# A change to a kernel

A Trainium2 kernel in raw Bass. Each change is traced through the code before it is run; then its result is given, and at the end why.

## The inputs

From the reference program:

~~~python
D_MODEL = 1024
BATCH = 1
SEQ = 512
DEPTH = 2
CHUNK = 64
N_MIXERS = 4
RMS_EPS = 1e-6
A_HEADS = 16
A_HEAD_DIM = D_MODEL // A_HEADS
A_WIDTH = A_HEADS * A_HEAD_DIM
A_LEFT_CHUNKS = 8
A_BAND = (A_LEFT_CHUNKS + 1) * CHUNK
A_MAX_REL = 256
A_REL_SIZE = (CHUNK - 1) + A_MAX_REL + 1
SG_FF = 6 * D_MODEL
SG_HALF = SG_FF // 2
SG_GROUPS = 8
SG_WINDOW = 128
GLA_HEADS = 4
GLA_KEY_WIDTH = D_MODEL // 2
GLA_VALUE_WIDTH = D_MODEL
GLA_DK = GLA_KEY_WIDTH // GLA_HEADS
GLA_DV = GLA_VALUE_WIDTH // GLA_HEADS
GLA_GATE_RANK = 16
GLA_TAU = 16.0
GLA_IN_WIDTH = 2 * GLA_KEY_WIDTH + 2 * GLA_VALUE_WIDTH + GLA_GATE_RANK
SB_HEADS = 16
SB_HEAD_DIM = D_MODEL // SB_HEADS
SB_WIDTH = SB_HEADS * SB_HEAD_DIM
SB_BLOCK = 128
FFN_HIDDEN = 4 * D_MODEL
DEPTH_2 = 1
ATTN_WIDTH = 512
N_HEADS = 8
HEAD_DIM = 64
N_KV_GROUPS = 2
HEADS_PER_GROUP = N_HEADS // N_KV_GROUPS
KV_WIDTH = N_KV_GROUPS * HEAD_DIM
CMP_LEN = 32
CMP_STRIDE = 16
CMP_HIDDEN = 256
SEL_BLOCK = 64
SEL_TOPN = 16
def setup_inputs(seed=0):
    out = dict(first_inputs(seed))
    for name, value in second_inputs(seed + 1).items():
        if name != "x":
            out[name + "_2"] = value
    return out
def setup_inputs(seed=0):
    import zlib
    import numpy as np
    out = dict(_drawn_inputs(seed))
    spreads = {}
    factors = {'norm_mix': 3.529,
     'a_q_gain': 8.0,
     'a_k_gain': 8.0,
     'a_rel_bias': 3.118,
     'b_v_gain': 6.637,
     'b_b_s': 5.618,
     'b_ada_2': 8.0,
     'norm_g_2': 8.0,
     'q_norm_g_2': 8.0,
     'k_cmp_norm_g_2': 21.679,
     'k_slc_norm_g_2': 8.0,
     'k_win_norm_g_2': 8.0,
     'cmp_pos_k_2': 8.0,
     'cmp_pos_v_2': 8.0,
     'cmp_w1_k_2': 6.278,
     'cmp_w2_k_2': 6.613,
     'ssm_a_re_2': 64.0,
     'ssm_a_im_2': 64.0,
     'ssm_log_dt_2': 64.0,
     'ssm_b_re_2': 64.0,
     'ssm_b_im_2': 64.0,
     'ssm_c_re_2': 64.0,
     'ssm_c_im_2': 64.0,
     'glu_w_2': 3.521,
     'glu_b_2': 200.0}
    for name, (base, spread) in spreads.items():
        noise = np.random.default_rng([zlib.crc32(name.encode()), seed]).standard_normal(out[name].shape)
        drawn = base * np.exp(spread * noise) if base else spread * noise
        out[name] = __import__('jax').numpy.asarray(drawn.astype(out[name].dtype))
    for name, factor in factors.items():
        out[name] = (out[name] * factor).astype(out[name].dtype)
    return out
~~~

## The kernel

This version passes the check below. Parts that the changes do not touch are left out, as marked.

~~~python
import concourse.bass as bass
from concourse import mybir
from concourse.alu_op_type import AluOpType as ALU
from contextlib import ExitStack
import math
F32 = mybir.dt.float32
F32R = mybir.dt.float32r
ACT = mybir.ActivationFunctionType
AX = mybir.AxisListType
P = 128
T = 512
D = 1024
KT = D // P
TT = T // P
HT = T // 2
SLAB = 2048
# ... lines 17 to 45 left out
ADA_QKV = 16
ADA_FFN = (4, (1, 2, 4, 5)), (6, (0, 1, 2, 3, 4, 5))
ADA_BV = 0, 4, 4, 5, 4, 4
# ... lines 49 to 54 stand in the diff
G_ALL, CH, ST, L = 32, 16, 64, 8
NCH = T // L
GB = 8
# ... lines 58 to 61 left out
TAB = dict(Hc=GB * TAPS * CH, Hs=GB * TAPS * CH, Gt=GB * 2 * P, Er=GB * NCH, Ei=GB * NCH, r8=GB)
TAB_W = sum(TAB.values())
def program(nc, I, out, tab_d, tz_d):
    ctx = ExitStack()
    with ctx:
        sems = {}
        def sem(name):
            if name not in sems:
                sems[name] = ctx.enter_context(nc.semaphore(name))
            return sems[name]
        def sb(name, shape, dt=F32):
            return ctx.enter_context(nc.sbuf_tensor(name, shape, dt))
        ARENA = nc.sbuf_base + 31 & ~31
        placed = [0]
        def at(name, offset, shape, dt=F32):
            size = 4 * math.prod(shape[1:])
            assert ARENA + offset + size <= nc.sbuf_usable_end, (name, offset, size)
            return nc.alloc_sbuf_tensor_at(name, shape, dt, offset=ARENA + offset)
        def seq(name, shape, dt=F32):
            o = placed[0]
            placed[0] += 4 * math.prod(shape[1:]) + 31 & ~31
            return at(name, o, shape, dt)
        K = 1024
        placed[0] = 109 * K
        xT = seq("xT", [P, KT, T])
        h_hi = seq("h_hi", [P, KT, T], F32R)
        h_lo = seq("h_lo", [P, KT, T], F32R)
        assert placed[0] == 157 * K
        w_raw = seq("w_raw", [P, 2, SLAB])
        w_hi = seq("w_hi", [P, SLAB], F32R), seq("w_hi1", [P, SLAB], F32R)
        w_lo = seq("w_lo", [P, SLAB], F32R), seq("w_lo1", [P, SLAB], F32R)
# ... lines 93 to 97 left out
        ident = seq("ident", [P, P])
        ones = seq("ones", [P, P])
        eps = seq("eps", [P, 1])
        rstd = seq("rstd", [P, 32])
# ... lines 102 to 110 stand in the diff
        ada_first = [at(f"ada_first{k}", (44 + 8 * k if k < 6 else 8 * (k - 6)) * K, [P, 2, D]) for k in range(KT)]
        pre0 = at("pre0", 16 * K, [P, KT // 2, T])
        sq7 = at("sq7", 36 * K, [P, T])
# ... lines 114 to 116 left out
        pre = [at(f"pre{n + 1}", o, [P, KT // 2, HT]) for n, o in enumerate(PRE_AT)]
# ... lines 118 to 121 left out
        a_qT = at("a_qT", 0, [P, A_HEADS // 2, T])
        a_kT = at("a_kT", 16 * K, [P, A_HEADS // 2, T])
        a_v = at("a_v", 32 * K, [P, TT, D])
# ... lines 125 to 133 stand in the diff
        b_ws = at("b_ws", 80 * K, [P, SG_GROUPS, P])
        b_bs = at("b_bs", 84 * K, [P, SG_GROUPS, P])
# ... lines 136 to 194 left out
        PAR = ["xr", "th", "kk", "r1", "sn", "cs", "h2", "nr", "d2", "fr", "fs", "t1", "t2", "t3", "er", "ei"]
        par = {x: seq("s5_" + x, [P, GB]) for x in PAR}
# ... lines 197 to 210 left out
        def parts(tile, sizes):
            o, cut = 0, {}
# ... lines 213 to 216 left out
        def tables(tile):
            cut = parts(tile, TAB)
# ... lines 219 to 235 left out
        ps = [ctx.enter_context(nc.psum_tensor(f"ps{b}", [P, 512], F32)) for b in range(8)]
        block = ctx.enter_context(nc.Block())
        class Count:
# ... lines 239 to 243 left out
            def add(self, name, n=1):
                self.at[name] = self.at.get(name, 0) + n
                return self(name)
            def base(self, name):
                return self.at.get(name, 0)
            def loop(self, eng, turns, turn):
# ... lines 250 to 253 left out
                for name, n in self.at.items():
# ... lines 255 to 257 left out
        def ps_of(c):
            return ps[c.base("bank") % 8]
        def wait(eng, name, value):
# ... lines 261 to 269 stand in the diff
            def use(self, s):
                return self.starts.index(s) if s in self.starts else None
            def copy(self, s):
# ... lines 273 to 282 stand in the diff
        CMP_SCALE = {step + 4: i for step, (i, part) in CMP_STEPS.items() if part == 0}
        OUT_STEPS = {16 * i + 22: i for i in range(4)}
# ... lines 285 to 294 stand in the diff
                sp.dma_start(xT[:, 2 * i:2 * i + 2, :], I["xT"][:, 2 * i:2 * i + 2, :]).then_inc(sem(f"x_in{i}"), 16)
            for name, tile in (("ident", ident), ("norm_g", norm_g), ("mod_b", mod_b), ("aqk_g", aqk_g), ("bv_g", bv_g)):
                sp.dma_start(tile[:], I[name]).then_inc(sem("consts_in"), 16)
            for k in range(KT):
                for part in range(2):
                    sp.dma_start(ada_first[k][:, part, :], I["ada"][KT * part + k]).then_inc(sem(f"pair_in{k}"), 16)
                if k in (1, 3):
                    sp.dma_start(w_raw[:, k // 2, :], I["slabs"][k // 2]).then_inc(sem(f"raw_in{k // 2}"), 16)
            with sp.Fori(1, S_HQ // 2) as i:
                for s in range(2):
                    sp.wait_ge(sem("lo_done"), i * 2 + (s - 1))
                    sp.dma_start(w_raw[:, s, :], I["slabs"][i * 2 + s]).then_inc(sem(f"raw_in{s}"), 16)
            for n, slab in enumerate(H_SLABS):
                sp.wait_ge(sem("lo_done"), S_HQ + n - 1)
# ... lines 309 to 335 left out
                    gp.wait_ge(sem("s_done"), 2 * TT * (h // 2 - 1))
                gp.dma_start(a_bias[:, h % 4, :], I["a_bias"][h]).then_inc(sem(f"bias_in{h % 4}"), 16)
# ... lines 338 to 360 left out
            gp.wait_ge(sem("slab_used"), S_FFN0)
            s5_tables(0)
            gp.wait_ge(sem("slab_used"), S_BV)
# ... lines 364 to 367 left out
            gp.wait_ge(sem("slab_used"), S_FFN1)
# ... lines 369 to 377 left out
                    gp.wait_ge(sem("side_free"), H_READ)
# ... lines 379 to 385 left out
        def _(pe):
            c = Count()
            mm = nc.tensor.matmul
# ... lines 389 to 393 left out
            def three(o, w, x, start, stop, weights_move=False):
                for n, (a, b) in enumerate(((0, 0), (0, 1), (1, 0))):
                    l, r = (x[a], w[b]) if weights_move else (w[a], x[b])
                    last = mm(o, l, r, start=start and n == 0, stop=stop and n == 2)
                return last
            def slab_t(x, nk=KT, tiles=2, ready=None, first=True, final=True, after=None, banks=None, n=T, begun=None):
                s = c.base("slab") % 2
                wait(pe, "lo_done", c("slab", 1))
                for m in range(tiles):
                    b = banks[m] if banks else begun if begun is not None and m == 0 else bank()
                    for k in range(A_OUT if begun is not None and m == 0 else 0, nk):
                        if ready and m == 0:
                            pe.wait_ge(sem(ready[0]), c(ready[1], k + 1))
                        cols = slice((k * tiles + m) * P, (k * tiles + m + 1) * P)
                        last = three(b[:, 0:n], (w_hi[s][:, cols], w_lo[s][:, cols]), (x[0](k), x[1](k)),
                                     first and k == 0, final and k == nk - 1)
                    last.then_inc(sem("slab_used" if m == tiles - 1 else "acc_full"), 1)
# ... lines 411 to 418 left out
            def panel_natural(between=None):
                bs = [bank() for _ in range(TT)]
                for half in range(2):
                    s = c.base("slab") % 2
                    wait(pe, "lo_done", c("slab", 1))
                    for t in range(TT):
                        ts = slice(t * P, (t + 1) * P)
                        for kk in range(4):
                            k, cols = 4 * half + kk, slice(kk * 512, (kk + 1) * 512)
# ... lines 428 to 430 left out
                            last.then_inc(sem("slab_used"), 1)
                        elif half:
                            last.then_inc(sem("acc_full"), 1)
# ... lines 434 to 451 left out
                pe.wait_ge(sem("acc_free"), n)
# ... lines 453 to 463 left out
            def half_tiles(x, half, ready, beside):
                for j in range(2):
                    s = (c.base("slab") + j) % 2
                    wait(pe, "lo_done", c("slab", 1 + j))
                    for m in range(2):
                        b = bank()
                        for k in range(KT):
                            ready(k)
                            cols, ts = slice((k * 2 + m) * P, (k * 2 + m + 1) * P), slice(HT * half, HT * half + HT)
# ... lines 473 to 475 left out
                        last.then_inc(sem("slab_used" if half and m else "acc_full"), 1)
# ... lines 477 to 500 left out
            def head_natural():
                reserve(1)
                for half in range(2):
                    bs = []
                    for j in range(2):
                        s = (c.base("slab") + j) % 2
                        wait(pe, "lo_done", c("slab", 1 + j))
                        for t in range(2):
# ... lines 509 to 511 left out
                            for kk in range(4):
                                k, cols = 4 * j + kk, slice(kk * 512, (kk + 1) * 512)
                                h_ready(half, k)
                                last = three(bs[t][:], (w_hi[s][:, cols], w_lo[s][:, cols]), (h_hi[:, k, ts], h_lo[:, k, ts]),
                                             k == 0, k == KT - 1, weights_move=True)
                            if half and t:
                                last.then_inc(sem("slab_used"), 1)
                            elif j:
                                last.then_inc(sem("acc_full"), 1)
# ... lines 521 to 526 left out
            def transposes(src, signal, parts=P):
                b, col = bank(), 0
                for a in src:
                    w = a.shape[0]
                    last = nc.tensor.transpose(b[0:a.shape[-1], col:col + w], a, ident[0:w, 0:w])
# ... lines 532 to 572 stand in the diff
                    u = plan.use(s - burst)
                    if u is None:
                        continue
                    sl = c.base("slab") % 2
                    if burst == 0:
                        if plan.slab(s):
                            wait(pe, "lo_done", c("slab", 1))
                        wait(pe, "side_free", base[0])
                        base[0] += 1
                    n = KT // plan.bursts
                    for k in range(n * burst, n * burst + n):
                        o, w, x, move = pair(u, k, sl)
                        last = three(o, w, x, k == 0, k == KT - 1, weights_move=move)
                    if burst == plan.bursts - 1:
                        last.then_inc(sem("slab_used" if u % plan.uses == plan.uses - 1 else "acc_full"), 1)
                        if u % plan.uses == plan.uses - 1:
                            c.add("slab")
# ... lines 590 to 627 left out
                pe.wait_ge(sem("acc_free"), 1)
# ... lines 629 to 631 left out
            def first_panel():
                bs = [bank() for _ in range(TT)]
                for k in range(KT):
# ... lines 635 to 638 left out
                    for t in range(TT):
                        ts, cols = slice(t * P, (t + 1) * P), slice(k % 4 * 512, (k % 4 + 1) * 512)
                        last = three(bs[t][:], (w_hi[s][:, cols], w_lo[s][:, cols]), (h_hi[:, k, ts], h_lo[:, k, ts]),
                                     k == 0, k == KT - 1, weights_move=True)
                        if k == KT - 1 and t < TT - 1:
                            last.then_inc(sem("acc_full"), 1)
                    if k % 4 == 3:
                        last.then_inc(sem("slab_used"), 1)
# ... lines 647 to 654 left out
            for kind, p in A_WALK:
                if kind == "p" and p == 0:
                    first_panel()
                elif kind == "p":
                    panel_natural()
                elif kind == "v":
# ... lines 661 to 694 stand in the diff
            for _ in range(5):
                panel_natural()
            pe.wait_ge(sem("bws_masked"), 1)
            for ch in range(CHUNKS):
                for s in range(4):
                    def mix(m):
# ... lines 701 to 704 left out
                        for t in range(TT):
                            last = mm(b[:, t * P:(t + 1) * P], b_v[:, t, gm * P:(gm + 1) * P], b_ws[:, gm // 3, :], start=True, stop=True)
# ... lines 707 to 727 left out
            for kind in range(2):
                pe.wait_ge(sem("bl_done"), kind + 1)
                b = bank()
                for half in range(2):
                    s = c.base("slab") % 2
                    wait(pe, "lo_done", c("slab", 1))
                    for k in range(KT):
                        cols, j = slice(k * 256, (k + 1) * 256), 8 * half + k
                        last = three(b[0:2 * CMP_PAD, 0:256], (w_hi[s][:, cols], w_lo[s][:, cols]), (bl_hi[:, j, :], bl_lo[:, j, :]),
                                     j == 0, j == 15, weights_move=True)
                    last.then_inc(sem("slab_used"), 1)
# ... lines 739 to 753 left out
            pe.wait_ge(sem("acc_free"), c("bank"))
# ... lines 755 to 763 left out
            def pair_h(u, k, sl):
                cols = slice((2 * k + u % 2) * P, (2 * k + u % 2 + 1) * P)
                return ps[7][:], (w_hi[sl][:, cols], w_lo[sl][:, cols]), (h_hi[:, k, :], h_lo[:, k, :]), False
            def turn_u(b, part):
                pe.wait_ge(sem("side_free"), base[0])
# ... lines 769 to 780 left out
                pe.wait_ge(sem("side_free"), base[0])
# ... lines 782 to 792 left out
                pe.wait_ge(sem("side_free"), C_COPIED[i])
# ... lines 794 to 797 left out
            for s in range(NUH + 7):
                if s < NUH and s % 2 == 0:
                    i, it, br, _ = UNITS_H[s]
# ... lines 801 to 833 left out
                    pe.wait_ge(sem("side_free"), base[0])
# ... lines 835 to 841 left out
            pe.wait_ge(sem("side_free"), base[0])
# ... lines 843 to 872 left out
                last.then_inc(sem("slab_used" if o % 4 == 3 else "acc_full"), 1)
# ... lines 874 to 897 left out
                last.then_inc(sem("slab_used" if m == 3 else "acc_full"), 1)
# ... lines 899 to 912 left out
                          .then_inc(sem("slab_used" if (pair, j) == (1, 1) else "acc_full"), 1)
                c.add("slab")
        @block.scalar
        def _(act):
            c = Count()
            A = nc.scalar.activation
            def split():
                n = c.base("split")
                if c.reg is None and n >= N_SLABS:
                    return
                s = n % 2
                act.wait_ge(sem(f"raw_in{s}"), (c("split", -s) if c.reg is None else c("split", -s)) * 8 + 16)
                wait(act, "slab_used", c("split", -1))
                A(w_hi[s][:], w_raw[:, s, :], ACT.Copy).then_inc(sem("hi_done"), 1)
                c.add("split")
            def full(m, tiles=2):
                if m == tiles - 1:
                    act.wait_ge(sem("slab_used"), c("slab", 1))
                else:
                    act.wait_ge(sem("acc_full"), c.add("full"))
# ... lines 933 to 937 left out
                c.add("full", tiles - 1)
                c.add("bank", tiles)
# ... lines 940 to 961 left out
                act.wait_ge(sem("acc_free"), c("bank"))
# ... lines 963 to 1008 left out
                        act.wait_ge(sem("acc_free"), c("bank"))
# ... lines 1010 to 1015 left out
            def side(plan, s, place):
                if plan.slab(s):
                    split()
                u = plan.copy(s)
                if u is not None:
                    if u % plan.uses == plan.uses - 1:
                        c.add("slab")
                        act.wait_ge(sem("slab_used"), c("slab"))
                    else:
                        act.wait_ge(sem("acc_full"), c.add("full"))
                    o = place(u)
                    A(o, ps[7][:, 0:o.shape[-1]], ACT.Copy).then_inc(sem("side_free"), 1)
            def u_copy(b, part):
                act.wait_ge(sem("u_full"), 3 * b + part + 1)
                if part < 2:
                    o = U[:, :, 64 * part:64 * part + 64].rearrange("n g (j c) -> n j g c", c=CH)
# ... lines 1032 to 1062 stand in the diff
                    A(s5_i["dt"], s5_i["dt"], ACT.Exp).then_inc(sem("dt_done"), 1)
                elif s == 1:
                    act.wait_ge(sem("ang_done"), c("blk", 1))
                    wait(act, "s5_stored", c("blk") * (16 * (L + 1)))
                    A(par["r1"][:], par["xr"][:], ACT.Exp).then_inc(sem("trig_done"), 1)
                    A(tab["r8"], par["xr"][:], ACT.Exp, scale=float(L)).then_inc(sem("trig_done"), 1)
                    A(par["sn"][:], par["th"][:], ACT.Sin).then_inc(sem("trig_done"), 1)
                    A(par["h2"][:], par["th"][:], ACT.Sin, scale=0.5).then_inc(sem("trig_done"), 1)
                elif s == 6:
                    for q in range(4):
# ... lines 1073 to 1075 left out
                        A(o[:, :, 0:P], src, ACT.Copy)
                        A(o[:, :, P:P + ST], src[:, :, ST:P], ACT.Copy)
                        A(o[:, :, P + ST:2 * P], src[:, :, 0:ST], ACT.Copy, scale=-1.0).then_inc(sem("gt_done"), 1)
# ... lines 1079 to 1122 left out
                act.wait_ge(sem("acc_free"), c("bank", -behind))
                A(hid_hi[:, g % 4, ts], relu2[:, g % 2, 0:HT], ACT.Copy).then_inc(sem("hid_hi_done"), 1)
            def high(g, behind):
                act.wait_ge(sem("acc_free"), c("bank", -behind))
# ... lines 1127 to 1150 left out
            for kind, p in A_WALK:
                if kind == "p":
                    def square_a(t, b):
                        wait(act, "a_red", p)
                        act.wait_ge(sem("acc_free"), c("bank"))
# ... lines 1156 to 1158 left out
                    A(rstd[:], stat[:], ACT.Sqrt, bias=eps[:], scale=1.0 / HD).then_inc(sem("a_std"), 1)
                    if p == 0:
                        silu(1)
                elif kind == "v":
                    natural(None)
# ... lines 1164 to 1170 stand in the diff
            for p in range(6):
                (head_natural if p == 0 else natural)(
                    lambda t, b: A(b_v[:, t, p * 512:(p + 1) * 512], b[:], ACT.Gelu).then_inc(sem("bv_done"), 1))
            act.wait_ge(sem("v_red"), 1)
            A(stat[:, 0:TT], stat[:, 0:TT], ACT.Sqrt, bias=eps[:], scale=1.0 / SG_HALF).then_inc(sem("v_std"), 1)
            for ch in range(CHUNKS):
                for s in range(4):
                    split()
                    for m in range(2):
                        b = full(m)
                        wait(act, "acc_free", c("bank", -1))
                        A(b_u[:], b[:], ACT.Gelu).then_inc(sem("bu_done"), 1)
                        c.add("bank")
                        act.wait_ge(sem("acc_free"), c("bank"))
                        A(g_hi[:, 2 * s + m, :], b_vm[:], ACT.Copy).then_inc(sem("g_hi_done"), 1)
# ... lines 1186 to 1225 left out
            for s in range(NUH + 10):
# ... lines 1227 to 1234 left out
                    A(c_pt[i % 2][:].rearrange("p a b -> p (a b)"), ps[7][:, 0:256], ACT.Copy).then_inc(sem("side_free"), 1)
# ... lines 1236 to 1239 left out
                    act.wait_ge(sem("side_free"), ZA_READ)
# ... lines 1241 to 1248 left out
                if s < NUH:
# ... lines 1250 to 1253 left out
                    A(h_p[:, s % 8, 0:n], h_p[:, s % 8, 0:n], ACT.Exp, bias=neg_max[:, s % 8:s % 8 + 1], scale=-1.0,
                      accum_out=row_sum[:, s % 8:s % 8 + 1]).then_inc(sem("he_done"), 1)
# ... lines 1256 to 1260 left out
            act.wait_ge(sem("side_free"), SIDE_ALL)
# ... lines 1262 to 1283 left out
                    act.wait_ge(sem("acc_free"), c("bank", -2))
# ... lines 1285 to 1290 left out
        def _(dve):
            c = Count()
            V = nc.vector
            tt, ts_, stt, cp = V.tensor_tensor, V.tensor_scalar, V.scalar_tensor_tensor, V.tensor_copy
            def step(ins, *more):
                for i in (ins, *more):
                    i.then_inc(sem("dve_step"), 1)
                    c.add("step")
                dve.wait_ge(sem("dve_step"), c("step"))
            def split():
                n = c.base("split")
                if c.reg is None and n >= N_SLABS:
                    return
                s = n % 2
                dve.wait_ge(sem("hi_done"), c("split", 1))
                tt(w_lo[s][:], w_raw[:, s, :], w_hi[s][:].bitcast(F32), ALU.subtract).then_inc(sem("lo_done"), 1)
                c.add("split")
            def full(m, tiles=2):
                if m == tiles - 1:
                    dve.wait_ge(sem("slab_used"), c("slab", 1))
                else:
                    dve.wait_ge(sem("acc_full"), c.add("full"))
# ... lines 1313 to 1316 left out
                ins.then_inc(sem("acc_free"), n)
            def freed():
                dve.wait_ge(sem("acc_free"), c("bank"))
# ... lines 1320 to 1621 left out
            def first_pair(k):
                dve.wait_ge(sem(f"pair_in{k}"), 32)
                for part in range(2):
                    w, o = ada_first[k][:, part, :], KT * part + k
                    V.tensor_tensor_reduce(out=w, in0=w, in1=cond[:, 0, :], scale=1.0, scalar=0.0, op0=ALU.mult, op1=ALU.add,
                                           accum_out=mod_s[:, o:o + 1]).then_inc(sem("ada_used"), 1)
# ... lines 1628 to 1695 left out
            for kind, p in A_WALK:
                if kind == "p":
# ... lines 1698 to 1701 left out
                    step(V.reciprocal(stat[:], rstd[:]))
# ... lines 1703 to 1705 left out
                elif kind == "v":
# ... lines 1707 to 1713 left out
                    natural_end(lambda t, b: free(cp(a_v[:, t, p * 512:(p + 1) * 512], b[:])))
                    c.add("bank", 4)
# ... lines 1716 to 1758 stand in the diff
            tail(16, lambda s: ada(2, 0))
            dve.wait_ge(sem("cond_done"), 2)
            ffn(40, 0)
            for p in range(6):
# ... lines 1763 to 1765 left out
                def sq(t, b):
                    dve.wait_ge(sem("bv_done"), TT * p + t + 1)
                    v = b_v[:, t, p * 512:(p + 1) * 512]
                    free(V.tensor_tensor_reduce(out=b[:], in0=v, in1=v, scale=1.0, scalar=0.0, op0=ALU.mult, op1=ALU.add,
                                                accum_out=vss[:, t, p:p + 1]))
# ... lines 1771 to 1917 left out
                dve.wait_ge(sem("slab_used"), c("slab", 1))
# ... lines 1919 to 1925 left out
                def turned():
                    dve.wait_ge(sem("hT_turned"), kind + 1)
                    free(cp(hdn[:, kind, :, :], ps_of(c)[:, 0:4 * CMP_PAD].rearrange("p (m n) -> p m n", m=2)))
                    c.add("bank")
                    freed()
                    V.engine_nop().then_inc(sem("hdn_copied"), 1)
# ... lines 1932 to 1935 left out
            V.engine_nop().then_inc(sem("side_free"), 1)
# ... lines 1937 to 1960 left out
                    V.engine_nop().then_inc(sem("side_free"), 1)
# ... lines 1962 to 1972 left out
                        V.engine_nop().then_inc(sem("side_free"), 1)
# ... lines 1974 to 2083 left out
        K, N = w.shape
        return w.reshape(K // 512, 4, 128, N // 512, 512).transpose(3, 0, 2, 1, 4).reshape(-1, 128, SLAB)
    def transposed(w):
        K, N = w.shape
# ... lines 2088 to 2098 left out
    cols = np.cumsum([0, 512] + [128] * 6 + [512, 24, 512, 512])
# ... lines 2100 to 2114 left out
    A = {"slabs": slabs, "ada": np.concatenate([ada(a["ada_w"][0]), ada(a["ada_w"][1]), ada(a["w_ada_2"][0])]),
         "xT": a["x"][0].T.reshape(KT, 128, T).transpose(1, 0, 2), "ident": np.eye(128),
         "norm_g": np.stack([col(a["norm_mix"][0]), col(a["norm_ffn"][0]), col(a["norm_mix"][1]), col(a["norm_ffn"][1]),
                             col(a["norm_g_2"][0])], 1),
         "mod_b": np.concatenate([col(a["ada_b"][0]), col(a["ada_b"][1]), col(a["b_ada_2"][0])], 1),
         "aqk_g": np.stack([np.tile(a["a_q_gain"][0], 2), np.tile(a["a_k_gain"][0], 2)], 1),
         "bv_g": col(a["b_v_gain"][0]), "c": np.concatenate([a["c"], a["c_2"]])}
    p, y = np.arange(128)[:, None], np.arange(T)[None, :]
    bias = a["a_rel_bias"][0][:, np.clip(p - y + 384, -63, 256) + 63]
# ... lines 2124 to 2158 left out
    arrays, I = {}, {}
# ... lines 2160 to 2162 left out
        I[name] = nc.dram_tensor(f"in_{name}", v.shape, F32, kind="ExternalInput").ap()
# ... lines 2164 to 2170 left out
~~~

## The check

Each version is built for the chip and then run in the instruction-level simulator with its race detector on. The run must end, and the outputs must be finite and agree with the reference within bounds. A version can fail by a data race, a semaphore race, a deadlock, NaN or inf, wrong values, a read of memory that it has not written, or a refusal by the build. The simulator fills memory that was never written with NaN and refuses most reads of bytes that still belong to an earlier tile.

## Change 1, to the kernel above

~~~diff
--- before.py
+++ after.py
@@ -49,6 +49,7 @@
 A_HEADS, HD = 16, 64
 A_EARLY = 4
 A_ADA = 8
+GROUP = 2 * (TT + 1) * P
 SG_HALF, SG_GROUPS = 3072, 8
 H_HEADS, H_GROUPS, N_BR = 8, 2, 3
 CMP_N, CMP_PAD = 31, 32
@@ -102,9 +103,8 @@
         stat = seq("stat", [P, 32])
         aqk_g = seq("aqk_g", [P, 2])
         bv_g = seq("bv_g", [P, SG_HALF // P])
-        neg_max = seq("neg_max", [P, 8])
-        row_sum = seq("row_sum", [P, 8])
-        row_inv = seq("row_inv", [P, 8])
+        soft = seq("soft", [P, 3, 12])
+        neg_max, row_sum, row_inv = (soft[:, n, :] for n in range(3))
         vss = seq("vss", [P, TT, 6])
         ada_raw = at("ada_raw", 93 * K, [P, 2, D])
         cond = at("cond", 101 * K, [P, 2, D])
@@ -125,9 +125,9 @@
         a_qn = at("a_qn", 48 * K, [P, 2, TT, 512])
         a_sq = at("a_sq", 64 * K, [P, TT, 512])
         a_bias = at("a_bias", 48 * K, [P, 4, T])
-        a_p = at("a_p", 56 * K, [P, 8, T])
-        a_pt = at("a_pt", 72 * K, [P, 4, T])
-        a_oT = at("a_oT", 80 * K, [P, A_EARLY, T])
+        a_p = at("a_p", 56 * K, [P, 3, GROUP])
+        a_pt = at("a_pt", 71 * K, [P, 2, GROUP])
+        a_oT = at("a_oT", 81 * K, [P, A_EARLY, T])
         b_v = at("b_v", 0, [P, TT, SG_HALF])
         g_hi = at("g_hi", 48 * K, [P, KT, T], F32R)
         g_lo = at("g_lo", 64 * K, [P, KT, T], F32R)
@@ -261,9 +261,15 @@
             if not isinstance(value, int) or value > 0:
                 eng.wait_ge(sem(name), value)
         A_WALK = [("p", 0), ("p", 1), ("x", 0), ("p", 2), ("x", 1), ("p", 3), ("x", 2), ("v", 0)]
-        UNITS_A = [(h + par, it) for h in range(0, A_HEADS, 2) for it in range(TT) for par in range(2)]
+        GROUPS_A = [(h, its) for h in range(0, A_HEADS, 2) for its in ((3, 0), (2, 1))]
         UNITS_H = [(i, it, br, g) for i in range(4) for it in range(TT) for br in (1, 2) for g in range(H_GROUPS)]
-        NUA, NUH = len(UNITS_A), len(UNITS_H)
+        NGA, NUH = len(GROUPS_A), len(UNITS_H)
+        def cut(its, q):
+            n = [P * (it + 1) for it in its]
+            o = q * n[0] if q < 2 else 2 * n[0] + (q - 2) * n[1]
+            return slice(o, o + n[q // 2])
+        def turned(its, r):
+            return cut(its, r) if r < 2 else slice(cut(its, 2).start, GROUP)
         class Side:
             def __init__(self, starts, uses, bursts=1):
                 self.starts, self.uses, self.bursts = starts, uses, bursts
@@ -273,10 +279,15 @@
                 return self.use(s - self.bursts)
             def slab(self, s):
                 return s in self.starts[::self.uses]
-        SIDE_A, SIDE_H = Side([0, 8, 14, 20, 26, 30, 34, 38], TT, 2), Side([1, 11, 22, 33, 44, 55], 2, 2)
-        A_BANKS = {0: 2, 2: 1, 4: 0}
-        A_OUT = 6
-        A_KEPT = [41 + i for i in range(A_EARLY)]
+        SIDE_H = Side([1, 11, 22, 33, 44, 55], 2, 2)
+        A_SCORES, A_TURNED, A_O = ((4, 5), (6, 0)), (1, 2), 3
+        A_BURSTS = [(0, 0), (0, 0), (0, 1), (1, 0), (1, 0), (1, 1), (2, 0), (2, 1), (3, 0), (3, 1), (4, 0), (4, 1),
+                    (5, 0), (6, 0), (7, 0), (8, 0)]
+        A_SIDE = len(A_BURSTS) // 2
+        A_DONE = [A_BURSTS[2 * u + 1][0] for u in range(A_SIDE)]
+        A_FIRST_OUT = [(16, 1), (16, 1), (17, 0), (17, 1), (18, 0), (18, 1)]
+        A_OUT = len(A_FIRST_OUT)
+        A_KEPT = [9 + i for i in range(A_EARLY)]
         KCT_STEP = 4
         U_STEPS = {step: (n // 3, n % 3) for n, step in enumerate((8, 16, 18, 20, 27, 29, 38, 40, 49, 51, 58, 60))}
         CMP_STEPS = {step: (n // 2, n % 2) for n, step in enumerate((6, 14, 25, 31, 36, 42, 47, 53))}
@@ -285,10 +296,10 @@
         ATT_PARTS = (1,), (2, 3), (4, 5), (6,)
         ZA_STEP = SIDE_H.starts[1] + 3
         H_USES = sorted([*SIDE_H.starts, KCT_STEP, *U_STEPS, *CMP_STEPS])
-        H_READ = len(SIDE_A.starts) + 1 + H_USES.index(SIDE_H.starts[-1]) + 1
-        ZA_READ = len(SIDE_A.starts) + 1 + H_USES.index(SIDE_H.starts[1]) + 1
-        C_COPIED = [len(SIDE_A.starts) + 1 + H_USES.index(step) + 1 for step, (i, part) in CMP_STEPS.items() if part == 1]
-        SIDE_ALL = len(SIDE_A.starts) + 1 + len(H_USES)
+        H_READ = A_SIDE + 1 + H_USES.index(SIDE_H.starts[-1]) + 1
+        ZA_READ = A_SIDE + 1 + H_USES.index(SIDE_H.starts[1]) + 1
+        C_COPIED = [A_SIDE + 1 + H_USES.index(step) + 1 for step, (i, part) in CMP_STEPS.items() if part == 1]
+        SIDE_ALL = A_SIDE + 1 + len(H_USES)
         @block.sync
         def _(sp):
             for i in range(KT // 2):
@@ -532,41 +543,50 @@
                     col += w
                 last.then_inc(sem(signal), 1)
             def attention_a(score, value, extra):
-                for s in range(NUA + 7):
-                    if s < NUA and s % 2 == 0:
-                        if s in A_BANKS:
-                            pe.wait_ge(sem("acc_free"), c("bank", -A_BANKS[s]))
-                        if s >= 2:
-                            pe.wait_ge(sem("s_done"), s - 1)
-                        for j in range(2):
-                            q, k, n = score(UNITS_A[s + j])
-                            last = mm(ps[(s + j) % 3][:, 0:n], q, k, start=True, stop=True)
-                        last.then_inc(sem("s_full"), 1)
-                    u = s - 6
-                    if 0 <= u < NUA:
-                        n = P * (UNITS_A[u][1] + 1)
-                        pe.wait_ge(sem("p_ready"), u + 1)
-                        if u >= 2:
-                            pe.wait_ge(sem("pt_ready"), u - 1)
-                        for j in range(0, n, P):
-                            last = nc.tensor.transpose(ps[3 + u % 2][:, j:j + P], a_p[:, u % 8, j:j + P], ident[:])
-                        last.then_inc(sem("t_full"), 1)
-                    u = s - 8
-                    if u >= 0 and s % 2 == 0:
-                        h, it = UNITS_A[u]
+                for s in range(NGA + 3):
+                    if s < NGA:
+                        h, its = GROUPS_A[s]
+                        for pair in range(2):
+                            if s == 0:
+                                pe.wait_ge(sem("acc_free"), c("bank", pair - 4))
+                            else:
+                                pe.wait_ge(sem("s_done"), 4 * s - 2 + 2 * pair)
+                            for par in range(2):
+                                q, k, n = score(h + par, its[pair])
+                                last = mm(ps[A_SCORES[pair][par]][:, 0:n], q, k, start=True, stop=True)
+                            last.then_inc(sem("s_full"), 1)
+                    g = s - 2
+                    if 0 <= g < NGA:
+                        its = GROUPS_A[g][1]
+                        for r in range(3):
+                            v = 3 * g + r
+                            if r == 2:
+                                extra(s, 0)
+                            pe.wait_ge(sem("p_ready"), 4 * g + (1, 2, 4)[r])
+                            if v >= 2:
+                                pe.wait_ge(sem("pt_ready"), v - 1)
+                            p = turned(its, r)
+                            for j in range(0, p.stop - p.start, P):
+                                last = nc.tensor.transpose(ps[A_TURNED[v % 2]][:, j:j + P], a_p[:, g % 3, p.start + j:p.start + j + P], ident[:])
+                            last.then_inc(sem("t_full"), 1)
+                    else:
+                        extra(s, 0)
+                    extra(s, 1)
+                    g = s - 3
+                    if g >= 0:
+                        h, its = GROUPS_A[g]
                         i = h // 2
-                        pe.wait_ge(sem("pt_ready"), u + 2)
-                        if it == 0 and i >= 2:
-                            if i - 2 < A_EARLY:
-                                pe.wait_ge(sem("o_kept"), i - 1)
-                            else:
-                                pe.wait_ge(sem("xo_lo"), i - 1)
-                        for j in range(it + 1):
-                            for par in range(2):
-                                last = mm(ps[5 + i % 2][HD * par:HD * par + HD, it * P:(it + 1) * P], value(UNITS_A[u + par], j),
-                                          a_pt[:, (u + par) % 4, j * P:(j + 1) * P], start=j == 0, stop=j == it, skip_group_check=True)
+                        pe.wait_ge(sem("pt_ready"), 3 * g + 3)
+                        if g % 2 == 0 and i:
+                            pe.wait_ge(sem("o_kept" if i <= A_EARLY else "xo_lo"), i)
+                        for pair in range(2):
+                            it = its[pair]
+                            for j in range(it + 1):
+                                for par in range(2):
+                                    o = cut(its, 2 * pair + par).start + j * P
+                                    last = mm(ps[A_O][HD * par:HD * par + HD, it * P:(it + 1) * P], value(h + par, j),
+                                              a_pt[:, g % 2, o:o + P], start=j == 0, stop=j == it, skip_group_check=True)
                         last.then_inc(sem("o_full"), 1)
-                    extra(s)
             base = [0]
             def side(plan, s, pair):
                 for burst in range(plan.bursts):
@@ -661,34 +681,47 @@
                     panel_natural(lambda: turn_x(3))
                 else:
                     turn_x(p)
-            def score_a(u):
-                h, it = u
+            def score_a(h, it):
                 r = slice(HD * (h % 2), HD * (h % 2) + HD)
                 return a_qT[r, h // 2, it * P:(it + 1) * P], a_kT[r, h // 2, 0:P * (it + 1)], P * (it + 1)
-            def value_a(u, j):
-                if u in ((8, 0), (12, 0)):
-                    pe.wait_ge(sem("side_free"), TT if u[0] == 8 else 2 * TT)
-                return a_v[:, j, u[0] * HD:(u[0] + 1) * HD]
-            def pair_a(u, k, sl):
-                t, cols = u % TT, slice(k * 256, (k + 1) * 256)
-                return (ps[7][:, 0:256], (w_hi[sl][:, cols], w_lo[sl][:, cols]),
-                        (h_hi[:, k, t * P:(t + 1) * P], h_lo[:, k, t * P:(t + 1) * P]), True)
+            def value_a(h, j):
+                if h in (8, 12) and j == 0:
+                    pe.wait_ge(sem("side_free"), TT if h == 8 else 2 * TT)
+                return a_v[:, j, h * HD:(h + 1) * HD]
+            def side_a(b):
+                u, part, sl = b // 2, b % 2, c.base("slab") % 2
+                if part == 0:
+                    if u % TT == 0:
+                        wait(pe, "lo_done", c("slab", 1))
+                    wait(pe, "side_free", u - 1)
+                t = u % TT
+                for k in range(4 * part, 4 * part + 4):
+                    cols = slice(k * 256, (k + 1) * 256)
+                    last = three(ps[7][:, 256 * (u % 2):256 * (u % 2) + 256], (w_hi[sl][:, cols], w_lo[sl][:, cols]),
+                                 (h_hi[:, k, t * P:(t + 1) * P], h_lo[:, k, t * P:(t + 1) * P]), k == 0, k == KT - 1, weights_move=True)
+                if part:
+                    last.then_inc(sem("slab_used" if t == TT - 1 else "acc_full"), 1)
+                    if t == TT - 1:
+                        c.add("slab")
             out_bank = []
             def first_out(k):
                 sl = c.base("slab") % 2
                 if k == 0:
-                    pe.wait_ge(sem("s_done"), NUA)
+                    pe.wait_ge(sem("s_done"), 4 * NGA)
                     wait(pe, "lo_done", c("slab", 1))
                     out_bank.append(bank())
                 pe.wait_ge(sem("xo_lo"), k + 1)
                 three(out_bank[0][:], (w_hi[sl][:, 2 * k * P:(2 * k + 1) * P], w_lo[sl][:, 2 * k * P:(2 * k + 1) * P]),
                       (h_hi[:, k, :], h_lo[:, k, :]), k == 0, False)
-            def beside_a(s):
-                side(SIDE_A, s, pair_a)
-                k = s - (NUA + 7 - A_OUT)
-                if k >= 0:
-                    first_out(k)
+            def beside_a(s, slot):
+                for b, at_ in enumerate(A_BURSTS):
+                    if at_ == (s, slot):
+                        side_a(b)
+                for k, at_ in enumerate(A_FIRST_OUT):
+                    if at_ == (s, slot):
+                        first_out(k)
             attention_a(score_a, value_a, beside_a)
+            base[0] = A_SIDE
             tail(H, ready=("xo_lo", "xo"), begun=out_bank[0])
             ffn()
             head_natural()
@@ -1032,31 +1065,42 @@
                     A(o, ps[7][0:NCH, :].rearrange("n (j g c) -> n j g c", j=4, g=8), ACT.Copy).then_inc(sem("side_free"), 1)
                 else:
                     A(UT[:, GB * b:GB * b + GB, :], ps[7][:].rearrange("p (g n) -> p g n", n=NCH), ACT.Copy).then_inc(sem("side_free"), 1)
-            def attention_a(place):
-                for s in range(8 * (KT - 1) + 16):
-                    side(SIDE_A, s, place)
-                    u = s - 6
-                    if 0 <= u < NUA:
-                        n = P * (UNITS_A[u][1] + 1)
-                        act.wait_ge(sem("t_full"), u + 1)
-                        if u >= 4:
-                            act.wait_ge(sem("o_full"), u // 2 - 1)
-                        A(a_pt[:, u % 4, 0:n], ps[3 + u % 2][:, 0:n], ACT.Copy).then_inc(sem("pt_ready"), 1)
-                    if s < NUA:
-                        n = P * (UNITS_A[s][1] + 1)
-                        act.wait_ge(sem("s_done"), s + 1)
-                        if s >= 8:
-                            act.wait_ge(sem("p_ready"), s - 7)
-                        A(a_p[:, s % 8, 0:n], a_p[:, s % 8, 0:n], ACT.Exp, bias=neg_max[:, s % 8:s % 8 + 1], scale=-1.0,
-                          accum_out=row_sum[:, s % 8:s % 8 + 1]).then_inc(sem("e_done"), 1)
+            def attention_a():
+                for s in range(NGA + 4):
+                    i = (s - 5) // 2
+                    if s % 2 and i >= A_EARLY:
+                        act.wait_ge(sem("o_full"), 2 * i + 2)
+                        A(h_hi[:, i, :], ps[A_O][:], ACT.Copy).then_inc(sem("xo_hi"), 1)
+                    if s == 0:
+                        split()
+                    for q in range(4):
+                        if s < NGA:
+                            its = GROUPS_A[s][1]
+                            p, n = a_p[:, s % 3, cut(its, q)], 4 * (s % 3) + q
+                            act.wait_ge(sem("s_done"), 4 * s + q + 1)
+                            A(p, p, ACT.Exp, bias=neg_max[:, n:n + 1], scale=-1.0, accum_out=row_sum[:, n:n + 1]).then_inc(sem("e_done"), 1)
+                        g = s - 2
+                        if 0 <= g < NGA and q < 3:
+                            p = turned(GROUPS_A[g][1], q)
+                            act.wait_ge(sem("t_full"), 3 * g + q + 1)
+                            if g >= 2:
+                                act.wait_ge(sem("o_full"), g - 1)
+                            A(a_pt[:, g % 2, p], ps[A_TURNED[(3 * g + q) % 2]][:, 0:p.stop - p.start], ACT.Copy).then_inc(sem("pt_ready"), 1)
+                    for u, done in enumerate(A_DONE):
+                        if done == s:
+                            if u % TT == TT - 1:
+                                c.add("slab")
+                                act.wait_ge(sem("slab_used"), c("slab"))
+                            else:
+                                act.wait_ge(sem("acc_full"), c.add("full"))
+                            A(a_v[:, u % TT, 512 + 256 * (u // TT):768 + 256 * (u // TT)], ps[7][:, 256 * (u % 2):256 * (u % 2) + 256],
+                              ACT.Copy).then_inc(sem("side_free"), 1)
+                            if u == TT - 1:
+                                split()
                     if s in A_KEPT:
                         i = A_KEPT.index(s)
                         act.wait_ge(sem("o_kept"), i + 1)
                         A(h_hi[:, i, :], a_oT[:, i, :], ACT.Copy).then_inc(sem("xo_hi"), 1)
-                    i = (s - 15) // 8
-                    if s % 8 == 7 and i >= A_EARLY:
-                        act.wait_ge(sem("o_full"), 4 * i + 4)
-                        A(h_hi[:, i, :], ps[5 + i % 2][:], ACT.Copy).then_inc(sem("xo_hi"), 1)
             def s5_stage(s):
                 if s == 0:
                     act.wait_ge(sem("s5_in"), c("blk", 1) * 32)
@@ -1164,7 +1208,7 @@
                     c.add("bank", 4)
                 else:
                     c.add("bank", 4)
-            attention_a(lambda u: a_v[:, u % TT, 512 + 256 * (u // TT):768 + 256 * (u // TT)])
+            attention_a()
             tail()
             ffn()
             act.wait_ge(sem("s5_stored"), 16 * (L + 1) * 2)
@@ -1716,43 +1760,47 @@
                 else:
                     turned_x(p)
             ada_put()
-            for s in range(8 * (KT - 1) + 17):
-                if s < NUA:
-                    h, it = UNITS_A[s]
-                    n = P * (it + 1)
-                    if it == 0:
-                        dve.wait_ge(sem(f"bias_in{h % 4}"), 16 * (h // 4 + 1))
-                    dve.wait_ge(sem("s_full"), s // 2 + 1)
-                    if s >= 8:
-                        dve.wait_ge(sem("t_full"), s - 7)
-                    V.tensor_tensor_reduce(out=a_p[:, s % 8, 0:n], in0=ps[s % 3][:, 0:n], in1=a_bias[:, h % 4, P * (TT - 1 - it):T], scale=-1.0,
-                                           scalar=3e38, op0=ALU.add, op1=ALU.min, accum_out=neg_max[:, s % 8:s % 8 + 1])\
-                     .then_inc(sem("s_done"), 1)
-                if SIDE_A.slab(s):
+            for s in range(NGA + 4):
+                for q in range(4):
+                    if s < NGA:
+                        h, its = GROUPS_A[s][0] + q % 2, GROUPS_A[s][1]
+                        it, n = its[q // 2], P * (its[q // 2] + 1)
+                        if s % 2 == 0 and q < 2:
+                            dve.wait_ge(sem(f"bias_in{h % 4}"), 16 * (h // 4 + 1))
+                        if q % 2 == 0:
+                            dve.wait_ge(sem("s_full"), 2 * s + q // 2 + 1)
+                        if s >= 3 and q == 0:
+                            dve.wait_ge(sem("t_full"), 3 * (s - 2))
+                        m = 4 * (s % 3) + q
+                        V.tensor_tensor_reduce(out=a_p[:, s % 3, cut(its, q)], in0=ps[A_SCORES[q // 2][q % 2]][:, 0:n],
+                                               in1=a_bias[:, h % 4, P * (TT - 1 - it):T], scale=-1.0,
+                                               scalar=3e38, op0=ALU.add, op1=ALU.min, accum_out=neg_max[:, m:m + 1])\
+                         .then_inc(sem("s_done"), 1)
+                    i = (s - 5) // 2
+                    if q == 1 and s % 2 and 0 <= i < KT:
+                        if i < A_EARLY:
+                            dve.wait_ge(sem("o_full"), 2 * i + 2)
+                            cp(a_oT[:, i, :], ps[A_O][:]).then_inc(sem("o_kept"), 1)
+                        else:
+                            dve.wait_ge(sem("xo_hi"), i + 1)
+                            tt(h_lo[:, i, :], ps[A_O][:], h_hi[:, i, :].bitcast(F32), ALU.subtract).then_inc(sem("xo_lo"), 1)
+                if s in (0, A_DONE[TT - 1]):
                     split()
-                u = s - 3
-                if 0 <= u < NUA and s % 2:
-                    n, h2 = P * (UNITS_A[u][1] + 1), slice(u % 8, u % 8 + 2)
-                    dve.wait_ge(sem("e_done"), u + 2)
-                    step(V.reciprocal(row_inv[:, h2], row_sum[:, h2]))
-                    for v in (u, u + 1):
-                        ts_(a_p[:, v % 8, 0:n], a_p[:, v % 8, 0:n], row_inv[:, v % 8:v % 8 + 1], None, ALU.mult).then_inc(sem("p_ready"), 1)
-                if s - 1 in A_KEPT:
-                    i = A_KEPT.index(s - 1)
+                g = s - 1
+                if 0 <= g < NGA:
+                    its, m = GROUPS_A[g][1], slice(4 * (g % 3), 4 * (g % 3) + 4)
+                    dve.wait_ge(sem("e_done"), 4 * g + 4)
+                    step(V.reciprocal(row_inv[:, m], row_sum[:, m]))
+                    for q in range(4):
+                        p, n = a_p[:, g % 3, cut(its, q)], 4 * (g % 3) + q
+                        ts_(p, p, row_inv[:, n:n + 1], None, ALU.mult).then_inc(sem("p_ready"), 1)
+                if s in A_KEPT:
+                    i = A_KEPT.index(s)
                     dve.wait_ge(sem("xo_hi"), i + 1)
                     tt(h_lo[:, i, :], a_oT[:, i, :], h_hi[:, i, :].bitcast(F32), ALU.subtract).then_inc(sem("xo_lo"), 1)
-                i = (s - 16) // 8
-                if s % 8 == 0 and 0 <= i < KT:
-                    if i < A_EARLY:
-                        dve.wait_ge(sem("o_full"), 4 * i + 4)
-                        cp(a_oT[:, i, :], ps[5 + i % 2][:]).then_inc(sem("o_kept"), 1)
-                    else:
-                        dve.wait_ge(sem("xo_hi"), i + 1)
-                        tt(h_lo[:, i, :], ps[5 + i % 2][:], h_hi[:, i, :].bitcast(F32), ALU.subtract).then_inc(sem("xo_lo"), 1)
-                q = (s - 8) // 4
-                if s >= 8 and s % 4 == 0 and q < A_ADA:
+                if 2 <= s < 2 + A_ADA:
                     ada(1, 0)
-                    if q == A_ADA - 1:
+                    if s == 1 + A_ADA:
                         ada_put()
             c.add("slab", 2)
             c.add("full", 2 * (TT - 1))
~~~

### Trace

1. The diff, in order.
   - `GROUP` = 2·5·128 = 1280.
   - `neg_max`, `row_sum` and `row_inv` become rows of `soft` [P,3,12].
   - `a_p` is at 56K (3 slots), `a_pt` at 71K (2 slots), `a_oT` at 81K.
   - `GROUPS_A`, `cut` and `turned` replace `UNITS_A`.
   - Bank constants: scores ((4,5),(6,0)), transposes 1 and 2, output 3. `A_BURSTS`, `A_DONE` and `A_FIRST_OUT` are new; `A_KEPT` gets new steps.
   - The PE loop, `side_a` (both halves of `ps[7]`) and `first_out` are rewritten.
   - The ACT loop and the DVE loop are rewritten on `s_done`, `e_done`, `p_ready`, `t_full`, `pt_ready`, `o_full`, `o_kept`, `xo_hi`, `xo_lo`, `side_free`.

2. Space and shapes. `a_p` takes 3·1280·4 = 15K, 56K to 71K. `a_pt` takes 10K, to 81K. `a_oT` takes 8K, to 89K, below `ada_raw` at 93K. Besides `ada_first[5]` (84K to 92K), any tenant of 88K to 89K is in lines left out. `soft` takes 160 rounded bytes against 96, a small growth. For (3,0), `cut` gives 0:512, 512:1024, 1024:1152, 1152:1280; for (2,1), 384, 384, 256, 256. `turned(its,2)` is 256 or 512 wide, so it fits a bank. The H code indexes `neg_max` by s%8, inside 12 columns.

3. Do the first scores find free banks? The removed waits gave ps0 and ps1 at `bank-2`, ps2 at `bank-1`, and everything at `bank`. That fits the v panel holding ps0 to ps3, freed last. The new pair 0 (ps4, ps5) waits `bank-4`; pair 1 (ps6, ps0) waits `bank-3`, when ps0 is free. The full `bank` wait is gone. ps1, ps2, ps3 and `a_v` are reached after `p_ready`, which DVE increments behind its v copies. VectorE is strict FIFO by the Trainium skill's PSUM page, and a later instruction's completion carries the earlier ones, so this closes. The exact bank counter is in lines left out.

4. Score reuse. At s=1 pair 0 waits `s_done` 2 and pair 1 waits 4; at s=15, 58 and 60. DVE waits `s_full` 2s+1 and 2s+2. Slots of `a_p`: DVE at s=3 waits `t_full` 3, all transposes of group 0. `neg_max` columns 4(s%3)+q stay under 12, and `e_done` 4g+4 was waited for before reuse. Bias reload at `s_done` 8(h//2−1) still means a whole head pair, since two groups make 8. Closed.

5. Transposes and values. Transpose v waits `pt_ready` v−1, so v=8 waits for 7: its bank's earlier reader v=6 is done. `a_pt` slot g%2 waits `o_full` g−1, the values of g−2. In ps3, `start` clears bits only after the previous columns finished, and data stays. i=1..4 waits `o_kept` i; i=5 waits `xo_lo` 5. Both count exactly one release per earlier i.

6. Can the loops lock? A middle trip, s=5: PE scores need `s_done` 18 and 20, from DVE s=4. DVE q=0 needs `s_full` 11 and `t_full` 9, from PE s=4. DVE q=1 needs `o_full` 2, the end of PE s=4, which needs `pt_ready` 6 from ACT s=3. PE s=5 then waits `o_kept` 1, which DVE now gives. Late: ACT s=13 needs `o_full` 10 from PE s=12; DVE then gives `xo_lo` 5 for PE s=13. Last: s=19 needs `o_full` 16 from PE s=18. `first_out` k=5 at (18,1) needs `xo_lo` 6, from DVE s=15. No cycle appears.

7. Side slabs. `A_DONE` = [0,1,1,2,3,4,6,8]. The second `split` falls after u=3 at s=2 on ACT, and at s=2 on DVE, as `A_DONE[TT-1]` says. Values for h=8 come at s=11 after `side_free` 4, for h=12 at s=15 after 8. `base[0] = A_SIDE` = 8 equals the former count. `h_hi` is overwritten from s=9, after ACT's `slab_used` wait for u=7 at s=8.

8. Is `ps[7]` safe in halves? PE writes `ps[7][:, 256 * (u % 2):256 * (u % 2) + 256]` after `wait(pe, "side_free", u - 1)`. ACT reads `ps[7][:, 256 * (u % 2):...]` and then increments `side_free`. By hand:
   - u=0: bursts (0,0),(0,0), columns 0:256, no wait; PE increments `acc_full`.
   - u=1: part 0 at (0,1), columns 256:512. The value is 0, so no wait is emitted. Nothing else lies between on PE: at s=0 there are no transposes or values.
   - ACT copies u=0 from columns 0:256 at the end of its step s=0, after four exponentials.
   
   So PE's u=1 writes follow u=0 without regard to ACT's copy. Part 1 follows at (1,0), after scores that wait for `s_done` 2 and 4, which also do not follow that copy.

9. Does a different column range suffice? The Trainium skill's PSUM page says two engines touching one bank × quadrant collide even at disjoint columns, a TensorE write against a ScalarE read included, with no arbitration, and readers can take wrong data. Both accesses cover all 128 partitions of bank 7. For u=2 the wait is `side_free` 1, which covers only u=0's copy; u=1's copy may still run while u=2 writes. By its `side_free` wait alone, the same holds for every u up to 7, whose wait is 6 and leaves u=6's copy open. The old code used one half and waited on `side_free` for every former use, so this pairing is new.

10. Could another semaphore order u=1's writes behind u=0's copy? The copy's only increment is `side_free`. For later u, `pt_ready` or `o_full` from later ACT work may cover some copies by ACT program order, but at s=0 and s=1 no such wait precedes the writes of u=1. The question ends in a real unordered pair.

11. Weighing. Data values, slots and counts agree, and no lock was found. The bank-7 pair is unordered on every schedule, beginning with u=1 against the copy of u=0. The doubt is only whether disjoint columns count as a conflict in the detector. The forecast is a PSUM bank conflict on `ps[7]` between PE's side writes and ACT's side copy.

Verdict before the run: it fails with a data race (chance of passing: 33 in 100).

### Result

The version failed with a data race.

~~~text
PsumBankConflict: PSUM bank conflict (core 0): Activation READ(ps7) and the earlier PE WRITE(ps7) both use PSUM bank 7, partitions 0-31, and nothing orders them: the earlier instruction is PE instruction #592 and engine Activation is only synchronized with PE instructions through #580.
Prior Instruction I-1306 :  PE Matmult out=[dt.float32@ps7_set+256:[[512, 128], [1, 256]]] in=[dt.float32r@w_hi_53_set+768:[[2048, 128], [1, 256]], dt.float32r@h_lo_51_set+1664:[[4096, 128], [1, 128]]] start_tensor_calc=False stop_tensor_calc=False tile_size=(128, 128) tile_position=(0, 0) 
Current Instruction I-10558 : ACT Activation wait:S[acc_full]>=16 out=[dt.float32@a_v_95_set+512:[[4096, 128], [1, 256]]] in=[dt.float32@ps7_set:[[512, 128], [1, 256]], 0, 1, 0] func=ActivationFunctionType.Copy  update:S[side_free]++1
~~~

## Trying a fix

Steps 8 and 9 found it. PE #592 is the last matmul of `u = 1`, part 0 (`k = 3`, `ps7` column 256); ACT's read from column 0 is the copy of `u = 0`, which waits `acc_full` 16. PE must wait for `u` copies, one more than `u - 1`.

~~~diff
--- before.py
+++ after.py
@@ -694,5 +694,5 @@
                     if u % TT == 0:
                         wait(pe, "lo_done", c("slab", 1))
-                    wait(pe, "side_free", u - 1)
+                    wait(pe, "side_free", u)
                 t = u % TT
                 for k in range(4 * part, 4 * part + 4):
~~~

Each `u` now writes bank 7 only after the copy of `u - 1`, whichever half it uses. The new risk is a deadlock. `A_DONE` puts the awaited copies in ACT steps 0, 1, 1, 2, 3, 4 and 6, while the waits stand in PE steps 0, 1, 2, 3, 4, 5 and 7. In steps 0 and 1 the needed scores precede the wait, so no cycle appears. An unseen tenant of 88K to 89K remains a doubt. Chance of passing: 77 in 100.

The patched version passed the check.

The pass confirms the added wait and shows no lock in the simulator; the patched version was not run on a chip. It cures the fault: each turn's first write in `ps7` follows the previous turn's copy. It gives up the overlap of a turn's matmuls with that copy, so the alternating halves gain nothing and one would do. The tenant of 88K to 89K was a guess at left-out lines; no fault showed there.

## Why change 1 failed

The rule that decides is in the Trainium skill's PSUM page: two engines conflict per bank and 32-partition quadrant, whichever columns they use. Before the change, one half served every turn and PE waited for `side_free` at `base[0]`, the count of all former uses. A run on the chip could go wrong: the page measured errors and wrong read data for overlapping accesses at disjoint columns; this overlap was not run on a chip.

The trace in hindsight. The forecast was right. Steps 8 and 9 decided it, with the missing wait and the bank rule; step 10 found no other semaphore in the way. One slip in step 6 does not bear on the fault: `s_full` 11 comes from the first score pair of PE s=5, not from PE s=4, which ends at 10; only `t_full` 9 is from PE s=4, and no lock follows, since that pair needs only `s_done` 18. Step 10 has another: it counts `o_full` as ACT work, but PE increments `o_full` and never waits for it in this loop; the step's conclusion stands without it. The result settles step 11's open doubt: the detector does count disjoint columns of one bank. Step 9's later pairs, such as u=2 against u=1's copy, are likely but not named by the message; the patched version orders them too. Step 3 rested on the bank counter and step 2 on any unseen tenant of 88K to 89K, both in left-out lines; the patched version keeps those placements and shows no fault there in the simulator.

To carry over. When a change double-buffers two column halves inside one PSUM bank and loosens the wait by one turn, check the order of the two engines by bank and quadrant: the write of one half and the other engine's read of the other half must be ordered, whichever comes first, if they share a bank and a quadrant.
